# Seeding the expert loop's hand-off semaphores with one initial count and shifting their waits, with new carrier instructions for the increments

A Trainium2 kernel in raw Bass, reviewed for correctness before it was run.

## The reference

~~~python
import jax, jax.numpy as jnp
from jax import lax
import numpy as np
D_MODEL = 1024
BATCH = 1
SEQ = 256
DEPTH = 2
CONV_WIDTH = D_MODEL // 2
CONV_GROUPS = 8
CONV_KERNEL = 31
N_HEADS = 8
HEAD_DIM = 64
N_KV_HEADS = 2
GQA = N_HEADS // N_KV_HEADS
ATTN_WIDTH = N_HEADS * HEAD_DIM
KV_WIDTH = N_KV_HEADS * HEAD_DIM
MIX_WIDTH = CONV_WIDTH + ATTN_WIDTH
N_BRANCH = 3
IN_WIDTH = 2 * CONV_WIDTH + ATTN_WIDTH + 6 * KV_WIDTH + N_HEADS * N_BRANCH
CMP_BLOCK = 32
CMP_STRIDE = 16
CMP_HIDDEN = 256
SEL_BLOCK = 64
SEL_TOPK = 8
WINDOW = 512
Q_BLOCK = 128
FORCE_BONUS = 1e4
NEG_INF = -1e30
D_FF = 2816
N_EXPERTS = 8
TOP_K = 2
D_FF_EXPERT = 3584
N_DENSE = (DEPTH + 1) // 2
N_MOE = DEPTH // 2
EPS = 1e-6
kernel_name = "hymba_conformer_nsa_moe_block"
def rms_norm(x, g):
    xf = x.astype(jnp.float32)
    xf = xf * lax.rsqrt(jnp.mean(xf * xf, axis=-1, keepdims=True) + EPS)
    return (xf * g.astype(jnp.float32)).astype(x.dtype)
def masked_softmax(s, mask):
    s = jnp.where(mask, s.astype(jnp.float32), NEG_INF)
    m = jnp.max(s, axis=-1, keepdims=True)
    p = jnp.where(mask, jnp.exp(s - m), 0.0)
    return p / jnp.maximum(jnp.sum(p, axis=-1, keepdims=True), 1e-30)
def conv_module(val, gate, dw_w, dw_b, ln_g, ln_b):
    B, S, C = val.shape
    u = val * jax.nn.sigmoid(gate)
    u = jnp.pad(u, ((0, 0), (CONV_KERNEL - 1, 0), (0, 0)))
    y = lax.conv_general_dilated(u, dw_w[:, None, :], window_strides=(1,), padding="VALID",
                                 dimension_numbers=("NWC", "WIO", "NWC"),
                                 feature_group_count=C) + dw_b
    yg = y.reshape(B, S, CONV_GROUPS, C // CONV_GROUPS).astype(jnp.float32)
    mu = jnp.mean(yg, axis=-1, keepdims=True)
    var = jnp.mean(jnp.square(yg - mu), axis=-1, keepdims=True)
    yn = ((yg - mu) * lax.rsqrt(var + EPS)).reshape(B, S, C)
    yn = yn * ln_g.astype(jnp.float32) + ln_b.astype(jnp.float32)
    return jax.nn.silu(yn).astype(val.dtype)
def nsa_attention(q, k_cmp, v_cmp, k_sel, v_sel, k_win, v_win, gate_logits, q_g, k_g,
                  pos_k, pos_v, ck_w1, ck_b1, ck_w2, ck_b2, cv_w1, cv_b1, cv_w2, cv_b2):
    dtype = q.dtype
    B, S = q.shape[:2]
    t = jnp.arange(S)
    def heads_kv(a):
        return a.reshape(B, S, N_KV_HEADS, HEAD_DIM).transpose(0, 2, 1, 3)
    qh = rms_norm(q.reshape(B, S, N_KV_HEADS, GQA, HEAD_DIM), q_g).transpose(0, 2, 3, 1, 4)
    qh = qh * (HEAD_DIM ** -0.5)
    ks = rms_norm(heads_kv(k_sel), k_g[1])
    vs = heads_kv(v_sel)
    kw = rms_norm(heads_kv(k_win), k_g[2])
    vw = heads_kv(v_win)
    n_cmp = (S - CMP_BLOCK) // CMP_STRIDE + 1
    c_start = jnp.arange(n_cmp) * CMP_STRIDE
    cidx = c_start[:, None] + jnp.arange(CMP_BLOCK)[None, :]
    def compress(a, pos, w1, b1, w2, b2):
        blk = heads_kv(a)[:, :, cidx] + pos
        blk = blk.reshape(B, N_KV_HEADS, n_cmp, CMP_BLOCK * HEAD_DIM)
        return jax.nn.silu(blk @ w1 + b1) @ w2 + b2
    kc = rms_norm(compress(k_cmp, pos_k, ck_w1, ck_b1, ck_w2, ck_b2), k_g[0])
    vc = compress(v_cmp, pos_v, cv_w1, cv_b1, cv_w2, cv_b2)
    s_c = jnp.einsum("bkgsd,bkcd->bkgsc", qh, kc)
    mask_c = (c_start + CMP_BLOCK - 1)[None, :] <= t[:, None]
    p_c = masked_softmax(s_c, mask_c)
    o_cmp = jnp.einsum("bkgsc,bkcd->bkgsd", p_c.astype(vc.dtype), vc)
    n_sel = S // SEL_BLOCK
    j = jnp.arange(n_sel)
    overlap = ((c_start[:, None] < (j[None, :] + 1) * SEL_BLOCK)
               & (c_start[:, None] + CMP_BLOCK > j[None, :] * SEL_BLOCK)).astype(jnp.float32)
    imp = jnp.einsum("bkgsc,cj->bksj", p_c, overlap)
    cur = (t // SEL_BLOCK)[:, None]
    forced = (j[None, :] == 0) | (j[None, :] == cur) | (j[None, :] == cur - 1)
    causal_blk = j[None, :] * SEL_BLOCK <= t[:, None]
    score = jnp.where(causal_blk, imp + jnp.where(forced, FORCE_BONUS, 0.0), NEG_INF)
    k_eff = min(SEL_TOPK, n_sel)
    _, sel_idx = lax.top_k(score, k_eff)
    n_qb = S // Q_BLOCK
    kblk = ks.reshape(B, N_KV_HEADS, n_sel, SEL_BLOCK, HEAD_DIM)
    vblk = vs.reshape(B, N_KV_HEADS, n_sel, SEL_BLOCK, HEAD_DIM)
    pad = ((0, 0), (0, 0), (WINDOW, 0), (0, 0))
    kw_pad = jnp.pad(kw, pad)
    vw_pad = jnp.pad(vw, pad)
    q_chunks = qh.reshape(B, N_KV_HEADS, GQA, n_qb, Q_BLOCK, HEAD_DIM).transpose(3, 0, 1, 2, 4, 5)
    idx_chunks = sel_idx.reshape(B, N_KV_HEADS, n_qb, Q_BLOCK, k_eff).transpose(2, 0, 1, 3, 4)
    bi = jnp.arange(B)[:, None, None, None]
    hi = jnp.arange(N_KV_HEADS)[None, :, None, None]
    band = jnp.arange(WINDOW + Q_BLOCK)
    def block_step(args):
        qc, ic, n = args
        start = n * Q_BLOCK
        tq = start + jnp.arange(Q_BLOCK)
        kg = kblk[bi, hi, ic]
        vg = vblk[bi, hi, ic]
        kpos = ic[..., None] * SEL_BLOCK + jnp.arange(SEL_BLOCK)
        m_s = (kpos <= tq[:, None, None]).reshape(B, N_KV_HEADS, 1, Q_BLOCK, k_eff * SEL_BLOCK)
        s_s = jnp.einsum("bkgqd,bkqnld->bkgqnl", qc, kg).reshape(
            B, N_KV_HEADS, GQA, Q_BLOCK, k_eff * SEL_BLOCK)
        p_s = masked_softmax(s_s, m_s).reshape(B, N_KV_HEADS, GQA, Q_BLOCK, k_eff, SEL_BLOCK)
        o_s = jnp.einsum("bkgqnl,bkqnld->bkgqd", p_s.astype(vg.dtype), vg)
        kb = lax.dynamic_slice_in_dim(kw_pad, start, WINDOW + Q_BLOCK, axis=2)
        vb = lax.dynamic_slice_in_dim(vw_pad, start, WINDOW + Q_BLOCK, axis=2)
        wpos = start - WINDOW + band
        m_w = ((wpos[None, :] <= tq[:, None]) & (wpos[None, :] > tq[:, None] - WINDOW)
               & (wpos[None, :] >= 0))
        s_w = jnp.einsum("bkgqd,bkjd->bkgqj", qc, kb)
        p_w = masked_softmax(s_w, m_w)
        o_w = jnp.einsum("bkgqj,bkjd->bkgqd", p_w.astype(vb.dtype), vb)
        return o_s, o_w
    o_sel, o_win = lax.map(block_step, (q_chunks, idx_chunks, jnp.arange(n_qb)))
    def unchunk(o):
        return o.transpose(1, 2, 3, 0, 4, 5).reshape(B, N_KV_HEADS, GQA, S, HEAD_DIM)
    g = jax.nn.sigmoid(gate_logits.astype(jnp.float32)).reshape(
        B, S, N_KV_HEADS, GQA, N_BRANCH).transpose(0, 2, 3, 1, 4)
    o = (g[..., 0:1] * o_cmp.astype(jnp.float32) + g[..., 1:2] * unchunk(o_sel).astype(jnp.float32)
         + g[..., 2:3] * unchunk(o_win).astype(jnp.float32))
    return o.transpose(0, 3, 1, 2, 4).reshape(B, S, ATTN_WIDTH).astype(dtype)
def swiglu(h, w1, w3, w2):
    return (jax.nn.silu(h @ w1) * (h @ w3)) @ w2
def moe_swiglu(h, router, w1, w3, w2):
    logits = (h @ router).astype(jnp.float32)
    top_vals, top_idx = lax.top_k(logits, TOP_K)
    top_w = jax.nn.softmax(top_vals, axis=-1)
    combine = jnp.sum(jax.nn.one_hot(top_idx, N_EXPERTS, dtype=jnp.float32) * top_w[..., None], axis=-2)
    y = jnp.zeros(h.shape, jnp.float32)
    for e in range(N_EXPERTS):
        y = y + combine[..., e:e + 1] * swiglu(h, w1[e], w3[e], w2[e]).astype(jnp.float32)
    return y.astype(h.dtype)
def setup_inputs(seed: int = 0) -> dict:
    key = jax.random.key(seed)
    ks = jax.random.split(key, 32)
    def nrm(k, shape, scale):
        return jax.random.normal(k, shape, jnp.float32) * scale
    L, Dh = DEPTH, HEAD_DIM
    return {
        "x": nrm(ks[0], (BATCH, SEQ, D_MODEL), 1.0),
        "attn_norm_g": 1.0 + nrm(ks[1], (L, D_MODEL), 0.02),
        "w_in": nrm(ks[2], (L, D_MODEL, IN_WIDTH), D_MODEL ** -0.5),
        "conv_dw_w": nrm(ks[3], (L, CONV_KERNEL, CONV_WIDTH), CONV_KERNEL ** -0.5),
        "conv_dw_b": nrm(ks[4], (L, CONV_WIDTH), 0.02),
        "conv_ln_g": 1.0 + nrm(ks[5], (L, CONV_WIDTH), 0.02),
        "conv_ln_b": nrm(ks[6], (L, CONV_WIDTH), 0.02),
        "q_norm_g": 1.0 + nrm(ks[7], (L, Dh), 0.02),
        "k_norm_g": 1.0 + nrm(ks[8], (L, N_BRANCH, Dh), 0.02),
        "cmp_pos_k": nrm(ks[9], (L, CMP_BLOCK, Dh), 0.1),
        "cmp_pos_v": nrm(ks[10], (L, CMP_BLOCK, Dh), 0.1),
        "cmp_k_w1": nrm(ks[11], (L, CMP_BLOCK * Dh, CMP_HIDDEN), (CMP_BLOCK * Dh) ** -0.5),
        "cmp_k_b1": nrm(ks[12], (L, CMP_HIDDEN), 0.02),
        "cmp_k_w2": nrm(ks[13], (L, CMP_HIDDEN, Dh), CMP_HIDDEN ** -0.5),
        "cmp_k_b2": nrm(ks[14], (L, Dh), 0.02),
        "cmp_v_w1": nrm(ks[15], (L, CMP_BLOCK * Dh, CMP_HIDDEN), (CMP_BLOCK * Dh) ** -0.5),
        "cmp_v_b1": nrm(ks[16], (L, CMP_HIDDEN), 0.02),
        "cmp_v_w2": nrm(ks[17], (L, CMP_HIDDEN, Dh), CMP_HIDDEN ** -0.5),
        "cmp_v_b2": nrm(ks[18], (L, Dh), 0.02),
        "w_out": nrm(ks[19], (L, MIX_WIDTH, D_MODEL), MIX_WIDTH ** -0.5),
        "ffn_norm_g": 1.0 + nrm(ks[20], (L, D_MODEL), 0.02),
        "dense_w1": nrm(ks[21], (N_DENSE, D_MODEL, D_FF), D_MODEL ** -0.5),
        "dense_w3": nrm(ks[22], (N_DENSE, D_MODEL, D_FF), D_MODEL ** -0.5),
        "dense_w2": nrm(ks[23], (N_DENSE, D_FF, D_MODEL), D_FF ** -0.5),
        "router_w": nrm(ks[24], (N_MOE, D_MODEL, N_EXPERTS), D_MODEL ** -0.5),
        "moe_w1": nrm(ks[25], (N_MOE, N_EXPERTS, D_MODEL, D_FF_EXPERT), D_MODEL ** -0.5),
        "moe_w3": nrm(ks[26], (N_MOE, N_EXPERTS, D_MODEL, D_FF_EXPERT), D_MODEL ** -0.5),
        "moe_w2": nrm(ks[27], (N_MOE, N_EXPERTS, D_FF_EXPERT, D_MODEL), D_FF_EXPERT ** -0.5),
    }
def reference(x, attn_norm_g, w_in, conv_dw_w, conv_dw_b, conv_ln_g, conv_ln_b, q_norm_g, k_norm_g,
              cmp_pos_k, cmp_pos_v, cmp_k_w1, cmp_k_b1, cmp_k_w2, cmp_k_b2,
              cmp_v_w1, cmp_v_b1, cmp_v_w2, cmp_v_b2, w_out, ffn_norm_g,
              dense_w1, dense_w3, dense_w2, router_w, moe_w1, moe_w3, moe_w2):
    sizes = [CONV_WIDTH, CONV_WIDTH, ATTN_WIDTH] + [KV_WIDTH] * 6 + [N_HEADS * N_BRANCH]
    offsets = [int(o) for o in np.cumsum(sizes)[:-1]]
    for layer in range(DEPTH):
        h = rms_norm(x, attn_norm_g[layer])
        z = h @ w_in[layer]
        c_val, c_gate, q, k_c, v_c, k_s, v_s, k_w, v_w, g_log = jnp.split(z, offsets, axis=-1)
        conv_out = conv_module(c_val, c_gate, conv_dw_w[layer], conv_dw_b[layer],
                               conv_ln_g[layer], conv_ln_b[layer])
        attn_out = nsa_attention(q, k_c, v_c, k_s, v_s, k_w, v_w, g_log,
                                 q_norm_g[layer], k_norm_g[layer], cmp_pos_k[layer], cmp_pos_v[layer],
                                 cmp_k_w1[layer], cmp_k_b1[layer], cmp_k_w2[layer], cmp_k_b2[layer],
                                 cmp_v_w1[layer], cmp_v_b1[layer], cmp_v_w2[layer], cmp_v_b2[layer])
        x = x + jnp.concatenate([conv_out, attn_out], axis=-1) @ w_out[layer]
        h = rms_norm(x, ffn_norm_g[layer])
        if layer % 2 == 0:
            i = layer // 2
            x = x + swiglu(h, dense_w1[i], dense_w3[i], dense_w2[i])
        else:
            i = layer // 2
            x = x + moe_swiglu(h, router_w[i], moe_w1[i], moe_w3[i], moe_w2[i])
    return x
_drawn_inputs = setup_inputs
def setup_inputs(seed=0):
    import zlib
    import numpy as np
    out = dict(_drawn_inputs(seed))
    spreads = {}
    factors = {'q_norm_g': 2.689,
     'k_norm_g': 4.149,
     'cmp_pos_k': 3.113,
     'cmp_k_b1': 8.0,
     'cmp_k_b2': 6.557,
     'cmp_v_b1': 2.822,
     'cmp_v_b2': 3.737}
    for name, (base, spread) in spreads.items():
        noise = np.random.default_rng([zlib.crc32(name.encode()), seed]).standard_normal(out[name].shape)
        drawn = base * np.exp(spread * noise) if base else spread * noise
        out[name] = __import__('jax').numpy.asarray(drawn.astype(out[name].dtype))
    for name, factor in factors.items():
        out[name] = (out[name] * factor).astype(out[name].dtype)
    return out
~~~

## The kernel before

This version passed the check below.

Parts that the change does not touch are left out, as marked.

~~~python
from contextlib import ExitStack
import concourse.bass as bass
from concourse import mybir
P = 128
BANK = 512
ALU = mybir.AluOpType
ACT = mybir.ActivationFunctionType
F32 = mybir.dt.float32
I32 = mybir.dt.int32
AX_X = mybir.AxisListType.X
NEG = -1e30
EPS = 1e-6
def hymba_trunk(nc, x, w_in, cmp_k_w1, cmp_v_w1, w_out, dense_w1, dense_w3, dense_w2,
                moe_w1, moe_w3, moe_w2, small, rows, router, out):
    S, D = x.shape
    L = w_in.shape[0]
    CONV = w_out.shape[1] // 2
    HD, KV, G = 64, 2, 4
    H = KV * G
    TAPS = 31
    CMP_BLOCK, CMP_STRIDE = 32, 16
    NCMP = (S - CMP_BLOCK) // CMP_STRIDE + 1
    CPAD = 32
    MC = CPAD + NCMP
    HID = cmp_k_w1.shape[2]
    FD = dense_w1.shape[1]
    E, FE = moe_w1.shape[0], moe_w1.shape[2]
    NT = S // P
    KD = D // P
    NH = D // BANK
    CC = CONV // P
    LP = CMP_BLOCK * HD // P
    ZA = w_in.shape[2] - 2 * CONV
    AW = H * HD
    KC0, VC0, KS0, VS0, KW0, VW0, GL0 = [AW + i * KV * HD for i in range(7)]
    PAD = TAPS - 1
    CAP = P
    PASSES = S // CAP
    FCH = FE // BANK
    FB = BANK // P
    DCH = [min(BANK, FD - c) for c in range(0, FD, BANK)]
    DFB = FD // P
    assert NT == 2 and NH == 2 and S <= 512 and FE % BANK == 0 and FD % P == 0 and L == 2
    sizes = [("attn_g", KD), ("ffn_g", KD), ("conv_w", CC * TAPS), ("conv_b", CC), ("ln_g", CC), ("ln_b", CC),
             ("q_g", 1), ("k_g", 3), ("pos", 2 * LP), ("w2", 2 * (HID // P) * HD)]
# ... lines 46 to 49 left out
    NSM = at
    assert small.shape[2] == NSM
    SLOTS, SLOT = 7, 8 * BANK
# ... lines 53 to 59 left out
    BASE = len(stream)
    place = {key: n for n, key in enumerate(stream)}
    expert_stream = [("e1", 0), ("e3", 0)]
    for c in range(1, FCH):
        expert_stream += [("e1", c), ("e3", c), ("e2", c - 1)]
    expert_stream += [("e2", FCH - 1)]
    XS = len(expert_stream)
    xplace = {key: m for m, key in enumerate(expert_stream)}
    assert XS % SLOTS == 0
    ctx = ExitStack()
    with ctx:
        def sb(name, shape, dt=F32):
            return ctx.enter_context(nc.sbuf_tensor(name, shape, dt))
        def sem(name):
            return ctx.enter_context(nc.semaphore(name))
# ... lines 75 to 90 left out
        minus_half = sb("minus_half", [P, 24])
        ss = sb("ss", [P, 2])
        rms = sb("rms", [P, 2])
        stat = sb("stat", [P, 24])
        rstat = sb("rstat", [P, 24])
# ... lines 96 to 107 left out
        wgt_tab = sb("wgt_tab", [P, NT, PASSES * E + 1])
        mcount = sb("mcount", [P, 2])
        trips_i = sb("trips_i", [P, 1], I32)
        ARENA = 11944
        arena = sb("arena", [P, ARENA])
# ... lines 113 to 153 left out
        bank = [ctx.enter_context(nc.psum_tensor(f"bank{b}", [P, BANK], F32)) for b in range(8)]
# ... lines 155 to 182 left out
        dve_step, act_step = sem("dve_step"), sem("act_step")
        logit_psum, lse_ready, lexp_ready, chosen_ready, pos_psum, trips_ready = (
            sem("logit_psum"), sem("lse_ready"), sem("lexp_ready"), sem("chosen_ready"), sem("pos_psum"),
            sem("trips_ready"))
        h1_full, h3_full, sg_ready, act_ready, down_done, y_drained = (
            sem("h1_full"), sem("h3_full"), sem("sg_ready"), sem("act_ready"), sem("down_done"), sem("y_drained"))
        b7_full, b7_drained, b4_full, b4_drained = (
            sem("b7_full"), sem("b7_drained"), sem("b4_full"), sem("b4_drained"))
        sel_ready, wsel_ready = sem("sel_ready"), sem("wsel_ready")
        trips_done, stored = sem("trips_done"), sem("stored")
        def slot(n):
            return ring[:, n % SLOTS, :]
# ... lines 195 to 236 left out
        NU = len(units)
        group_last = [max(n for n, un in enumerate(units) if un[0] == gi) for gi in range(len(groups))]
        def exp_count(l, n):
            return l * sum(un[5] for un in units) + sum(un[5] for un in units[:n + 1])
        block = ctx.enter_context(nc.Block())
        @block.sync
        def _(sp):
# ... lines 244 to 253 left out
            def stream_expert(j, e, first):
# ... lines 255 to 257 left out
                for m, (kind, c) in enumerate(expert_stream):
                    if m >= SLOTS:
                        pkind, pc = expert_stream[m - SLOTS]
                        sp.wait_ge(read_count(pkind), j * FCH + pc + 1)
                    elif first:
                        sp.wait_ge(*last_read(BASE + m - SLOTS))
                    else:
                        pkind, pc = expert_stream[XS + m - SLOTS]
                        sp.wait_ge(read_count(pkind), j * FCH + (pc + 1 - FCH))
                    dst = expert_view(kind, c)
                    if kind == "e2":
# ... lines 269 to 273 left out
            with sp.Fori(1, E) as j:
                stream_expert(j, j, False)
            sp.wait_ge(trips_ready, 1)
            trips = sp.value_load(trips_i[0:1, 0:1], min_val=E, max_val=PASSES * E)
            with sp.If(trips > E):
                with sp.Fori(E, PASSES * E) as j:
                    stream_expert(j, j - E, False)
            sp.wait_ge(trips_done, 1)
            for i in range(NT):
                sp.dma_start(out[i * P:(i + 1) * P, :], x_sb[:, i, :]).then_inc(stored, 16)
            sp.wait_ge(stored, 16 * NT)
        @block.gpsimd
        def _(pl):
# ... lines 287 to 316 left out
            for l in range(L):
                for m in (2 * l, 2 * l + 1):
                    if m % 2 == 0:
                        pl.wait_ge(ms_ready, m + 1)
                        nc.gpsimd.tensor_tensor(rms[:], ss[:], minus_half[:, 0:NT], ALU.pow).then_inc(rms_ready, 1)
                        pl.wait_ge(stat_ready, l + 1)
                        nc.gpsimd.tensor_tensor(rstat[:], stat[:], minus_half[:], ALU.pow).then_inc(rstat_ready, 1)
# ... lines 324 to 327 left out
                    else:
                        pl.wait_ge(rcstat_ready, l + 1)
                        pl.wait_ge(ms_ready, m + 1)
                        nc.gpsimd.tensor_tensor(rms[:], ss[:], minus_half[:, 0:NT], ALU.pow).then_inc(rms_ready, 1)
        @block.scalar
        def _(sc):
# ... lines 334 to 339 left out
            def square_sums(m):
# ... lines 341 to 344 left out
                for i in range(NT):
                    nc.scalar.activation(hn[:, i, :], x_sb[:, i, :], ACT.Square,
                                         accum_out=ss[:, i:i + 1]).then_inc(ss_ready, 1)
            for l in range(L):
                square_sums(2 * l)
# ... lines 350 to 354 left out
                for n in range(6):
                    c, i = divmod(n, NT)
                    w = min(BANK, ZA - c * BANK)
                    sc.wait_ge(z_psum, 6 * l + n + 1)
                    nc.scalar.copy(z[:, i, c * BANK:c * BANK + w], bank[2 + n][:, 0:w]).then_inc(z_ready, 1)
                sc.wait_ge(z_ready, 6 * l + 6)
                for i in range(NT):
# ... lines 362 to 365 left out
                sc.wait_ge(hidT_psum, l + 1)
                nc.scalar.copy(hidT[:, :, 0:MC],
                               bank[7][:, 0:4 * 2 * CPAD].rearrange("p (a n) -> p a n", a=4)[:, :, 0:MC]) \
                    .then_inc(hidT_ready, 1)
                sc.wait_ge(cmp_psum, 2 * l + 2)
                nc.scalar.copy(vc[0:MC, :], bank[6][0:MC, 0:HD]).then_inc(vc_ready, 1)
                sc.wait_ge(cs_ready, l + 1)
                for i in range(NT):
                    nc.scalar.activation(cp[:, i, :, :, 0:NCMP], cp[:, i, :, :, 0:NCMP], ACT.Exp).then_inc(cexp_ready, 1)
                def evacuate_cpT():
                    sc.wait_ge(cpT_psum, l + 1)
                    for i in range(NT):
                        nc.scalar.copy(cpT[0:2 * CPAD, i, :], bank[6 + i][0:2 * CPAD, :]).then_inc(cpT_ready, 1)
                def evacuate_pT(n):
                    gi, kv, i, b, h0, nh = units[n]
                    sc.wait_ge(pT_psum, NU * l + n + 1)
                    if gi >= 2:
                        sc.wait_ge(o_psum, 4 * l + gi - 1)
                    dst = probsT[:, gi % 2, b, 0:i + 1, h0 * P:(h0 + nh) * P]
                    src = bank[2 + n % 2][:].rearrange("p (k n) -> p k n", k=i + 1)
                    nc.scalar.copy(dst, src).then_inc(pT_ready, 1)
                def evacuate_o(gi):
                    kv, i = groups[gi]
                    sc.wait_ge(o_psum, 4 * l + gi + 1)
                    r = slice(kv * HD, (kv + 1) * HD)
                    nc.scalar.copy(mixT[r, CC:CC + G, i * P:(i + 1) * P],
                                   bank[4 + i][r, :].rearrange("p (g t) -> p g t", g=G)).then_inc(mix_ready, 1)
                for n in range(NU + 1):
                    if n < NU:
                        gi, kv, i, b, h0, nh = units[n]
                        keys = (i + 1) * P
                        sc.wait_ge(s_ready, NU * l + n + 1)
                        if n >= 2:
                            sc.wait_ge(pT_psum, NU * l + n - 1)
                        for h in range(nh):
                            nc.scalar.activation(probs[:, n % 2, h * keys:(h + 1) * keys],
                                                 scores[:, n % 2, h * keys:(h + 1) * keys], ACT.Exp,
                                                 bias=negmax[:, n % 2, h:h + 1],
                                                 accum_out=psumr[:, n % 2, h:h + 1]).then_inc(exp_ready, 1)
                    if n == 0:
                        evacuate_cpT()
                    if n >= 1:
                        evacuate_pT(n - 1)
                        for gi in range(len(groups)):
                            if n - 1 == group_last[gi] + 1:
                                evacuate_o(gi)
                evacuate_o(len(groups) - 1)
                sc.wait_ge(var_ready, 2 * (l + 1))
                nc.scalar.activation(sq[:, 0:CC * S], sq[:, 0:CC * S], ACT.Sqrt).then_inc(std_ready, 1)
                sc.wait_ge(yn_ready, l + 1)
                for c in range(CC):
                    nc.scalar.activation(mixT[:, c, :], y[:, c, :], ACT.Silu, scale=p_(l, "ln_g", c),
                                         bias=p_(l, "ln_b", c)).then_inc(conv_mix, 1)
                square_sums(2 * l + 1)
                if l == 0:
                    for f in range(DFB):
                        sc.wait_ge(ffn_psum, f + 1)
                        if f >= 4:
                            sc.wait_ge(dact_ready, f - 3)
                        nc.scalar.activation(dsg[:, f % 4, :], bank[4 + f % 4][:, 0:S], ACT.Silu).then_inc(dsg_ready, 1)
            sc.wait_ge(lse_ready, 1)
            nc.scalar.activation(rv[:, 3, :], rv[:, 2, :], ACT.Exp).then_inc(lexp_ready, 1)
            sc.wait_ge(trips_ready, 1)
            trips = sc.value_load(trips_i[0:1, 0:1], min_val=E, max_val=PASSES * E)
            with sc.Fori(0, trips) as j:
                def gate_silu(c):
                    sc.wait_ge(h1_full, j * FCH + c + 1)
                    sc.wait_ge(act_ready, j * FCH + max(c - 1, 0))
                    nc.scalar.activation(sg[:, c % 2, :], bank[c % 2][:], ACT.Silu).then_inc(sg_ready, 1)
                def drain_transposes(c):
                    sc.wait_ge(b4_full, j * (FCH + 2) + c + 1)
                    if c >= 2:
                        sc.wait_ge(down_done, j * FCH + c - 1)
                    nc.scalar.copy(actT[:, c % 2, :], bank[4][:]).then_inc(b4_drained, 1)
                gate_silu(0)
                for c in range(1, FCH):
                    gate_silu(c)
                    drain_transposes(c - 1)
                    if c == 3:
                        sc.wait_ge(b7_full, j * 5 + 3)
                        nc.scalar.copy(wselT[:], bank[7][:, 0:S]).then_inc(b7_drained, 1)
                drain_transposes(FCH - 1)
                sc.wait_ge(down_done, (j + 1) * FCH)
                for n in range(NH):
                    nc.scalar.copy(ye[:, n * BANK:(n + 1) * BANK], bank[5 + n][:]).then_inc(y_drained, 1)
        @block.vector
        def _(dv):
            steps = [0]
            def link(ins):
                steps[0] += 1
                ins.then_inc(dve_step, 1)
                dv.wait_ge(dve_step, steps[0])
            V = nc.vector
            def p_(l, name, i=0, n=1):
                return par[:, l, col[name] + i:col[name] + i + n]
            dv.wait_ge(par_loaded, 48)
            dv.wait_ge(const_ready, 7)
            dv.wait_ge(pads_ready, 2)
            def normalise(m):
                l, ffn = divmod(m, 2)
                dv.wait_ge(ss_ready, NT * (m + 1))
                V.tensor_scalar(ss[:], ss[:], 1.0 / D, EPS, ALU.mult, ALU.add).then_inc(ms_ready, 1)
                dv.wait_ge(rms_ready, m + 1)
                for i in range(NT):
                    V.tensor_scalar(hn[:, i, :], x_sb[:, i, :], rms[:, i:i + 1], None, ALU.mult).then_inc(hn_ready, 1)
                gain = p_(l, "ffn_g" if ffn else "attn_g", 0, KD)
                for q in range(4):
                    i, h = divmod(q, 2)
                    dv.wait_ge(hT_psum, 4 * m + q + 1)
                    V.tensor_tensor(hT[:, 4 * h:4 * h + 4, i * P:(i + 1) * P],
                                    bank[4 + q][:].rearrange("p (k t) -> p k t", k=4),
                                    gain[:, 4 * h:4 * h + 4].unsqueeze(2).to_broadcast([P, 4, P]),
                                    ALU.mult).then_inc(hT_ready, 1)
            def add_to_x(b, i, n):
                part = x_sb[:, i, n * BANK:(n + 1) * BANK]
                return V.tensor_tensor(part, part, bank[b][:], ALU.add)
            conv_n = [0]
            for l in range(L):
# ... lines 484 to 555 left out
                def masked_scores(n):
# ... lines 557 to 562 left out
                    link(V.tensor_tensor(s3, bank[n % 2][:].rearrange("p (h k) -> p h k", h=nh),
                                         causal[:, 2 * P - keys:].unsqueeze(1).to_broadcast([P, nh, keys]), ALU.add))
                    V.tensor_reduce(negmax[:, n % 2, 0:nh], s3, AX_X, ALU.max, negate=True).then_inc(s_ready, 1)
                dv.wait_ge(cmp_psum, 2 * l + 1)
                link(V.tensor_copy(kcn[0:MC, 0, :], bank[5][0:MC, 0:HD]))
# ... lines 568 to 579 left out
                for kv in range(KV):
                    cps = bank[6 + kv][:, 0:NT * G * CPAD].rearrange("p (i g c) -> p i g c", i=NT, g=G)
                    for i in range(NT):
                        link(V.tensor_tensor(cp[:, i, :, kv, 0:NCMP], cps[:, i, :, 0:NCMP],
                                             cneg[:, i, :].unsqueeze(1).to_broadcast([P, G, NCMP]), ALU.add))
                link(V.tensor_reduce(cmx[:], cflat, AX_X, ALU.max))
                V.tensor_tensor(cflat, cflat, cmx[:].unsqueeze(2).to_broadcast([P, NT * H, NCMP]),
                                ALU.subtract).then_inc(cs_ready, 1)
# ... lines 588 to 592 left out
                link(V.tensor_reduce(csum[:], cflat, AX_X, ALU.add))
                link(V.tensor_scalar(csum[:], csum[:], 1e-30, None, ALU.max))
                link(V.reciprocal(csum[:], csum[:]))
                dv.wait_ge(gates_ready, NT * (l + 1))
# ... lines 597 to 631 left out
                V.tensor_tensor(yf, yf, sq[:, 0:CC * S], ALU.mult).then_inc(yn_ready, 1)
                for n in range(NH):
                    for i in range(NT):
                        dv.wait_ge(wo_psum, 4 * l + 2 * n + i + 1)
                        add_to_x(2 * n + i, i, n).then_inc(x_ready, 1)
                normalise(2 * l + 1)
                if l == 0:
                    for f in range(DFB):
                        dv.wait_ge(dsg_ready, f + 1)
                        if f >= 4:
                            dv.wait_ge(ffn_down, f - 3)
                        V.tensor_tensor(dactT[:, f % 4, :], dsg[:, f % 4, :], bank[4 + f % 4][:, S:2 * S],
                                        ALU.mult).then_inc(dact_ready, 1)
                    dv.wait_ge(dense_psum, 1)
                    for n in range(NH):
                        for i in range(NT):
                            add_to_x(2 * n + i, i, n).then_inc(x_ready, 1)
            def r_(a):
                return rt[:, a]
            def bc(v):
                return v.unsqueeze(2).to_broadcast([P, NT, E])
            dv.wait_ge(logit_psum, 1)
            link(V.tensor_copy(r_(0), bank[0][:, 0:NT * E].rearrange("p (i e) -> p i e", i=NT)))
            def first_max(logit, top, onehot, tmp, idx):
                link(V.tensor_reduce(top, r_(logit), AX_X, ALU.max))
                link(V.tensor_tensor(r_(tmp), r_(logit), bc(top), ALU.is_equal))
                link(V.scalar_tensor_tensor(out=r_(tmp), in0=r_(tmp), scalar=-float(E), in1=eidx[:],
                                            op0=ALU.mult, op1=ALU.add))
                link(V.tensor_reduce(idx, r_(tmp), AX_X, ALU.min))
                link(V.tensor_scalar(idx, idx, float(E), None, ALU.add))
                link(V.tensor_tensor(r_(onehot), eidx[:], bc(idx), ALU.is_equal))
            first_max(0, rv[:, 0, :], 1, 2, rv[:, 4, :])
            link(V.scalar_tensor_tensor(out=r_(3), in0=r_(1), scalar=-3e38, in1=r_(0), op0=ALU.mult, op1=ALU.add))
            first_max(3, rv[:, 1, :], 4, 2, rv[:, 5, :])
            V.tensor_tensor(rv[:, 2, :], rv[:, 1, :], rv[:, 0, :], ALU.subtract).then_inc(lse_ready, 1)
            V.tensor_tensor(r_(5), r_(1), r_(4), ALU.add).then_inc(chosen_ready, 1)
            dv.wait_ge(lexp_ready, 1)
            link(V.tensor_scalar(rv[:, 6, :], rv[:, 3, :], 1.0, None, ALU.add))
            link(V.reciprocal(rv[:, 6, :], rv[:, 6, :]))
            link(V.tensor_tensor(rv[:, 7, :], rv[:, 6, :], rv[:, 3, :], ALU.mult))
            link(V.tensor_tensor(r_(6), r_(1), bc(rv[:, 6, :]), ALU.mult))
            link(V.tensor_tensor(r_(7), r_(4), bc(rv[:, 7, :]), ALU.mult))
            for q in range(PASSES):
                link(V.tensor_tensor(wgt_tab[:, :, q * E:(q + 1) * E], r_(6), r_(7), ALU.add))
            dv.wait_ge(pos_psum, 1)
            link(V.tensor_scalar(r_(8), r_(5), float(4 * S), -float(4 * S), ALU.mult, ALU.add))
            link(V.tensor_tensor(pos_tab[:, :, 0:E], r_(8), bank[1][:, 0:NT * E].rearrange("p (i e) -> p i e", i=NT),
                                 ALU.add))
            for q in range(1, PASSES):
                link(V.tensor_scalar(pos_tab[:, :, q * E:(q + 1) * E], pos_tab[:, :, 0:E], -float(q * CAP), None,
                                     ALU.add))
            link(V.memset(pos_tab[:, :, PASSES * E:], -1.0))
            link(V.tensor_reduce(mcount[:, 0:1], bank[1][:, NT * E:NT * E + E], AX_X, ALU.max))
            link(V.tensor_scalar(mcount[:, 0:1], mcount[:, 0:1], float(CAP), float(E), ALU.is_gt, ALU.mult))
            link(V.tensor_scalar(mcount[:, 0:1], mcount[:, 0:1], float(E), None, ALU.add))
            V.tensor_copy(trips_i[:], mcount[:, 0:1]).then_inc(trips_ready, 1)
            def select(j):
                for i in range(NT):
                    last = V.tensor_scalar(sel[:, i, :], iota_f[:], pos_tab[:, i, bass.ds(j, 1)], None, ALU.is_equal)
                    last.then_inc(sel_ready, 1)
            def drain_gather(h, count):
                dv.wait_ge(b7_full, count)
                V.tensor_tensor(xeT[:, 4 * h:4 * h + 4, :], bank[7][:].rearrange("p (k s) -> p k s", k=4),
                                p_(1, "ffn_g", 4 * h, 4).unsqueeze(2).to_broadcast([P, 4, CAP]),
                                ALU.mult).then_inc(b7_drained, 1)
            select(0)
            drain_gather(0, 1)
            drain_gather(1, 2)
            dv.wait_ge(trips_ready, 1)
            trips = dv.value_load(trips_i[0:1, 0:1], min_val=E, max_val=PASSES * E)
            with dv.Fori(0, trips) as j:
                for i in range(NT):
                    V.tensor_scalar(wsel[:, i, :], iota_f[:], pos_tab[:, i, bass.ds(j, 1)],
                                    wgt_tab[:, i, bass.ds(j, 1)], ALU.is_equal, ALU.mult).then_inc(wsel_ready, 1)
                for c in range(FCH):
                    dv.wait_ge(sg_ready, j * FCH + c + 1)
                    dv.wait_ge(h3_full, j * FCH + c + 1)
                    if c >= 2:
                        dv.wait_ge(b4_full, j * (FCH + 2) + c - 1)
                    V.tensor_tensor(act[:, c % 2, :], sg[:, c % 2, :], bank[2 + c % 2][:],
                                    ALU.mult).then_inc(act_ready, 1)
                    if c == 3:
                        select(j + 1)
                drain_gather(0, j * 5 + 4)
                drain_gather(1, j * 5 + 5)
                for q in range(2 * NT):
                    i, n = divmod(q, 2)
                    if q % 2 == 0:
                        dv.wait_ge(b7_full, j * 5 + 6 + q // 2)
                        add_to_x(7, i, n).then_inc(b7_drained, 1)
                    else:
                        dv.wait_ge(b4_full, j * (FCH + 2) + FCH + 1 + q // 2)
                        add_to_x(4, i, n).then_inc(b4_drained, 1)
            dv.wait_ge(b7_drained, trips * 5 + 2)
            dv.wait_ge(b4_drained, trips * (FCH + 2))
            V.memset(mcount[:], 0.0).then_inc(trips_done, 1)
        @block.tensor
        def _(pe):
            T = nc.tensor
            pe.wait_ge(const_ready, 7)
            pe.wait_ge(par_loaded, 48)
            def transpose_rows(m):
                for i in range(NT):
                    pe.wait_ge(hn_ready, NT * m + i + 1)
                    for h in range(2):
                        for k in range(4):
                            last = T.transpose(bank[4 + 2 * i + h][:, k * P:(k + 1) * P],
                                               hn[:, i, (4 * h + k) * P:(4 * h + k + 1) * P], ident[:])
                        last.then_inc(hT_psum, 1)
                pe.wait_ge(hT_ready, 4 * (m + 1))
            def product(dst, lhs, rhs, chunks):
                for n, k in enumerate(chunks):
                    last = T.matmul(dst, lhs(k), rhs(k), start=(n == 0), stop=(n == len(chunks) - 1))
                return last
            for l in range(L):
                transpose_rows(2 * l)
                wait_static(pe, "win", l, 0)
                wait_static(pe, "win", l, 1)
                for c in range(CC):
                    if c >= 2:
                        pe.wait_ge(u_ready, CC * l + c - 1)
                    for half in range(2):
                        w = view("win", l, half)
                        last = product(bank[c % 2][:, half * S:(half + 1) * S],
                                       lambda k: w[:, k, c * P:(c + 1) * P], lambda k: hT[:, k, :], range(KD))
                    last.then_inc(glu_psum, 1)
                for n in range(6):
                    c, i = divmod(n, NT)
                    if i == 0:
                        wait_static(pe, "win", l, 2 + c)
                    w = view("win", l, 2 + c)
                    product(bank[2 + n][:, 0:w.shape[2]], lambda k: hT[:, k, i * P:(i + 1) * P],
                            lambda k: w[:, k, :], range(KD)).then_inc(z_psum, 1)
                pe.wait_ge(zdup_ready, NT * (l + 1))
                for a in range(2):
                    for kv in range(KV):
                        for i in range(NT):
                            last = T.transpose(bank[3 + a][:, kv * S + i * P:kv * S + (i + 1) * P],
                                               zdup[:, i, 2 * a + kv].rearrange("p e d -> p (e d)"), ident[:])
                    last.then_inc(zdup_psum, 1)
                pe.wait_ge(qkn_ready, 8 * (l + 1))
                for i in range(NT):
                    for g in range(G):
# ... lines 775 to 880 left out
                pe.wait_ge(conv_mix, CC * (l + 1))
                for n in range(NH):
                    wait_static(pe, "wout", l, n)
                    w = view("wout", l, n)
# ... lines 885 to 888 left out
                if l == 0:
# ... lines 890 to 898 left out
                            last = product(bank[4 + f % 4][:, half * S:(half + 1) * S],
                                           lambda k: w[:, k, j * P:(j + 1) * P], lambda k: hT[:, k, :], range(KD))
                        last.then_inc(ffn_psum, 1)
                    def down(f):
                        c, j = divmod(f, FB)
                        if j == 0:
                            wait_static(pe, "d2", l, c)
                        pe.wait_ge(dact_ready, f + 1)
                        w = view("d2", l, c)
                        for n in range(NH):
                            for i in range(NT):
                                last = T.matmul(bank[2 * n + i][:], dactT[:, f % 4, i * P:(i + 1) * P],
                                                w[:, j, n * BANK:(n + 1) * BANK], start=(f == 0), stop=(f == DFB - 1))
                        last.then_inc(ffn_down, 1)
                    up(0)
                    for f in range(1, DFB):
                        up(f)
                        down(f - 1)
                    down(DFB - 1)
                    pe.wait_ge(ffn_down, DFB)
                    T.transpose(bank[7][:, 0:P], ident[:], ident[:]).then_inc(dense_psum, 1)
            for i in range(NT):
                last = product(bank[0][:, i * E:(i + 1) * E], lambda k: hT[:, k, i * P:(i + 1) * P],
                               lambda k: router_sb[:, k, :], range(KD))
            last.then_inc(logit_psum, 1)
            pe.wait_ge(chosen_ready, 1)
            chosen = rt[:, 5]
            T.matmul(bank[1][:, 0:E], before[:], chosen[:, 0, :], start=True, stop=True)
            T.matmul(bank[1][:, E:2 * E], ones[:], chosen[:, 0, :], start=True, stop=False)
            T.matmul(bank[1][:, E:2 * E], before[:], chosen[:, 1, :], start=False, stop=True)
            T.matmul(bank[1][:, 2 * E:3 * E], ones[:], chosen[:, 0, :], start=True, stop=False)
            T.matmul(bank[1][:, 2 * E:3 * E], ones[:], chosen[:, 1, :], start=False, stop=True).then_inc(pos_psum, 1)
            def gather(h):
                for k in range(4):
                    kk = 4 * h + k
                    for i in range(NT):
                        last = T.matmul(bank[7][:, k * CAP:(k + 1) * CAP], hn[:, i, kk * P:(kk + 1) * P],
                                        sel[:, i, :], start=(i == 0), stop=(i == NT - 1))
                last.then_inc(b7_full, 1)
            pe.wait_ge(sel_ready, NT)
            gather(0)
            pe.wait_ge(b7_drained, 1)
            gather(1)
            pe.wait_ge(trips_ready, 1)
            trips = pe.value_load(trips_i[0:1, 0:1], min_val=E, max_val=PASSES * E)
            with pe.Fori(0, trips) as j:
                def up(c):
                    pe.wait_ge(act_ready, j * FCH + max(c - 1, 0))
                    for kind, b, full in (("e1", c % 2, h1_full), ("e3", 2 + c % 2, h3_full)):
                        wait_expert(pe, kind, c, j)
                        w = expert_view(kind, c)
                        product(bank[b][:], lambda k: xeT[:, k, :], lambda k: w[:, k, :], range(KD)).then_inc(full, 1)
                def down(c):
                    pe.wait_ge(act_ready, j * FCH + c + 1)
                    pe.wait_ge(b4_drained, j * (FCH + 2) + c)
                    for k in range(FB):
                        last = T.transpose(bank[4][:, k * P:(k + 1) * P], act[:, c % 2, k * P:(k + 1) * P], ident[:])
                    last.then_inc(b4_full, 1)
                    if c == 0:
                        pe.wait_ge(y_drained, j * NH)
                    wait_expert(pe, "e2", c, j)
                    pe.wait_ge(b4_drained, j * (FCH + 2) + c + 1)
                    w = expert_view("e2", c)
                    for k in range(FB):
                        for n in range(NH):
                            last = T.matmul(bank[5 + n][:], actT[:, c % 2, k * P:(k + 1) * P],
                                            w[:, k, n * BANK:(n + 1) * BANK],
                                            start=(c == 0 and k == 0), stop=(c == FCH - 1 and k == FB - 1))
                    last.then_inc(down_done, 1)
                pe.wait_ge(b7_drained, j * 5 + 2)
                up(0)
                for c in range(1, FCH):
                    up(c)
                    if c == FCH - 1:
                        pe.wait_ge(sel_ready, (j + 2) * NT)
                        pe.wait_ge(b7_drained, j * 5 + 3)
                        gather(0)
                    down(c - 1)
                    if c == 2:
                        pe.wait_ge(wsel_ready, (j + 1) * NT)
                        for i in range(NT):
                            last = T.transpose(bank[7][:, i * P:(i + 1) * P], wsel[:, i, :], ident[:])
                        last.then_inc(b7_full, 1)
                pe.wait_ge(b7_drained, j * 5 + 4)
                gather(1)
                down(FCH - 1)
                pe.wait_ge(y_drained, (j + 1) * NH)
                pe.wait_ge(b7_drained, j * 5 + 5)
                for q in range(2 * NT):
                    i, n = divmod(q, 2)
                    b, full = ((7, b7_full), (4, b4_full))[q % 2]
                    if q == 1:
                        pe.wait_ge(b4_drained, j * (FCH + 2) + FCH)
                    if q == 2:
                        pe.wait_ge(b7_drained, j * 5 + 6)
                    if q == 3:
                        pe.wait_ge(b4_drained, j * (FCH + 2) + FCH + 1)
                    T.matmul(bank[b][:], wselT[:, i * P:(i + 1) * P], ye[:, n * BANK:(n + 1) * BANK],
                             start=True, stop=True).then_inc(full, 1)
def kernel(**inputs):
    import numpy as np
    import concourse.bacc as bacc
    from concourse import mybir as mb
    from concourse.bass_utils import run_bass_kernel_spmd
    a = {name: np.asarray(v) for name, v in inputs.items()}
    B, S, D = a["x"].shape
    L, P = a["w_in"].shape[0], 128
    HD, KV, G = 64, 2, 4
    def cols(v):
        return v.reshape(L, -1, P).transpose(0, 2, 1)
    def both(v):
        return np.concatenate([v, v], axis=2).transpose(0, 2, 1)
    def positions(v):
        return v.reshape(L, -1, 2, HD).transpose(0, 2, 3, 1).reshape(L, P, -1)
    def second(v):
        return v.reshape(L, -1, P, HD).transpose(0, 2, 1, 3).reshape(L, P, -1)
    taps = a["conv_dw_w"].transpose(0, 2, 1)
    small = np.concatenate([
        cols(a["attn_norm_g"]), cols(a["ffn_norm_g"]),
        taps.reshape(L, -1, P, taps.shape[2]).transpose(0, 2, 1, 3).reshape(L, P, -1),
        cols(a["conv_dw_b"]), cols(a["conv_ln_g"]), cols(a["conv_ln_b"]),
        both(a["q_norm_g"][:, None, :]), both(a["k_norm_g"]),
        positions(a["cmp_pos_k"]), positions(a["cmp_pos_v"]),
        second(a["cmp_k_w2"]), second(a["cmp_v_w2"])], axis=2)
    rows = np.concatenate([a["cmp_k_b1"], a["cmp_v_b1"], a["cmp_k_b2"], a["cmp_v_b2"]], axis=1)
    wo = a["w_out"]
    half = wo.shape[1] // 2
    att = wo[:, half:].reshape(L, KV, G, HD, D).transpose(0, 2, 1, 3, 4).reshape(L, half, D)
    w_out = np.concatenate([wo[:, :half], att], axis=1)
    args = [("x", a["x"][0]), ("w_in", a["w_in"]), ("cmp_k_w1", a["cmp_k_w1"]), ("cmp_v_w1", a["cmp_v_w1"]),
            ("w_out", w_out), ("dense_w1", a["dense_w1"][0]), ("dense_w3", a["dense_w3"][0]),
            ("dense_w2", a["dense_w2"][0]), ("moe_w1", a["moe_w1"][0]), ("moe_w3", a["moe_w3"][0]),
            ("moe_w2", a["moe_w2"][0]), ("small", small), ("rows", rows), ("router", a["router_w"][0])]
    nc = bacc.Bacc("TRN2", target_bir_lowering=False, num_devices=1)
    arrays, aps = {}, []
    for name, v in args:
        v = np.ascontiguousarray(v)
        arrays["in_" + name] = v
        aps.append(nc.dram_tensor("in_" + name, v.shape, mb.dt.from_np(v.dtype), kind="ExternalInput").ap())
    out = nc.dram_tensor("out_0", (S, D), mb.dt.float32, kind="ExternalOutput").ap()
    hymba_trunk(nc, *aps, out)
    r = run_bass_kernel_spmd(nc, [arrays], core_ids=[0])
    return r.results[0]["out_0"].reshape(B, S, D)
~~~

## The change

The change gives `act_ready`, `b4_drained` and `y_drained` one starting increment each before the expert loop, so that no wait in the first trip asks for a count of zero. Every later wait on the three semaphores is raised by one to match. The seeds ride on small spare instructions: two memsets of `mcount` on the Vector engine and a one-column copy on the Scalar engine. The closing `trips_done` signal moves to a memset of the trip-count tile, which is no longer needed at that point.

~~~diff
--- before.py
+++ after.py
@@ -424,14 +424,15 @@
                             sc.wait_ge(dact_ready, f - 3)
                         nc.scalar.activation(dsg[:, f % 4, :], bank[4 + f % 4][:, 0:S], ACT.Silu).then_inc(dsg_ready, 1)
             sc.wait_ge(lse_ready, 1)
             nc.scalar.activation(rv[:, 3, :], rv[:, 2, :], ACT.Exp).then_inc(lexp_ready, 1)
+            nc.scalar.copy(ss[:, 0:1], rms[:, 0:1]).then_inc(y_drained, 1)
             sc.wait_ge(trips_ready, 1)
             trips = sc.value_load(trips_i[0:1, 0:1], min_val=E, max_val=PASSES * E)
             with sc.Fori(0, trips) as j:
                 def gate_silu(c):
                     sc.wait_ge(h1_full, j * FCH + c + 1)
-                    sc.wait_ge(act_ready, j * FCH + max(c - 1, 0))
+                    sc.wait_ge(act_ready, j * FCH + max(c - 1, 0) + 1)
                     nc.scalar.activation(sg[:, c % 2, :], bank[c % 2][:], ACT.Silu).then_inc(sg_ready, 1)
                 def drain_transposes(c):
                     sc.wait_ge(b4_full, j * (FCH + 2) + c + 1)
                     if c >= 2:
@@ -684,8 +685,9 @@
             link(V.tensor_reduce(mcount[:, 0:1], bank[1][:, NT * E:NT * E + E], AX_X, ALU.max))
             link(V.tensor_scalar(mcount[:, 0:1], mcount[:, 0:1], float(CAP), float(E), ALU.is_gt, ALU.mult))
             link(V.tensor_scalar(mcount[:, 0:1], mcount[:, 0:1], float(E), None, ALU.add))
             V.tensor_copy(trips_i[:], mcount[:, 0:1]).then_inc(trips_ready, 1)
+            dv.wait_ge(trips_ready, 1)
             def select(j):
                 for i in range(NT):
                     last = V.tensor_scalar(sel[:, i, :], iota_f[:], pos_tab[:, i, bass.ds(j, 1)], None, ALU.is_equal)
                     last.then_inc(sel_ready, 1)
@@ -693,8 +695,10 @@
                 dv.wait_ge(b7_full, count)
                 V.tensor_tensor(xeT[:, 4 * h:4 * h + 4, :], bank[7][:].rearrange("p (k s) -> p k s", k=4),
                                 p_(1, "ffn_g", 4 * h, 4).unsqueeze(2).to_broadcast([P, 4, CAP]),
                                 ALU.mult).then_inc(b7_drained, 1)
+            V.memset(mcount[:, 0:1], 0.0).then_inc(act_ready, 1)
+            V.memset(mcount[:, 1:2], 0.0).then_inc(b4_drained, 1)
             select(0)
             drain_gather(0, 1)
             drain_gather(1, 2)
             dv.wait_ge(trips_ready, 1)
@@ -722,10 +726,10 @@
                     else:
                         dv.wait_ge(b4_full, j * (FCH + 2) + FCH + 1 + q // 2)
                         add_to_x(4, i, n).then_inc(b4_drained, 1)
             dv.wait_ge(b7_drained, trips * 5 + 2)
-            dv.wait_ge(b4_drained, trips * (FCH + 2))
-            V.memset(mcount[:], 0.0).then_inc(trips_done, 1)
+            dv.wait_ge(b4_drained, trips * (FCH + 2) + 1)
+            V.memset(trips_i[:, 0:1], 0).then_inc(trips_done, 1)
         @block.tensor
         def _(pe):
             T = nc.tensor
             pe.wait_ge(const_ready, 7)
@@ -942,23 +946,23 @@
             pe.wait_ge(trips_ready, 1)
             trips = pe.value_load(trips_i[0:1, 0:1], min_val=E, max_val=PASSES * E)
             with pe.Fori(0, trips) as j:
                 def up(c):
-                    pe.wait_ge(act_ready, j * FCH + max(c - 1, 0))
+                    pe.wait_ge(act_ready, j * FCH + max(c - 1, 0) + 1)
                     for kind, b, full in (("e1", c % 2, h1_full), ("e3", 2 + c % 2, h3_full)):
                         wait_expert(pe, kind, c, j)
                         w = expert_view(kind, c)
                         product(bank[b][:], lambda k: xeT[:, k, :], lambda k: w[:, k, :], range(KD)).then_inc(full, 1)
                 def down(c):
-                    pe.wait_ge(act_ready, j * FCH + c + 1)
-                    pe.wait_ge(b4_drained, j * (FCH + 2) + c)
+                    pe.wait_ge(act_ready, j * FCH + c + 2)
+                    pe.wait_ge(b4_drained, j * (FCH + 2) + c + 1)
                     for k in range(FB):
                         last = T.transpose(bank[4][:, k * P:(k + 1) * P], act[:, c % 2, k * P:(k + 1) * P], ident[:])
                     last.then_inc(b4_full, 1)
                     if c == 0:
-                        pe.wait_ge(y_drained, j * NH)
+                        pe.wait_ge(y_drained, j * NH + 1)
                     wait_expert(pe, "e2", c, j)
-                    pe.wait_ge(b4_drained, j * (FCH + 2) + c + 1)
+                    pe.wait_ge(b4_drained, j * (FCH + 2) + c + 2)
                     w = expert_view("e2", c)
                     for k in range(FB):
                         for n in range(NH):
                             last = T.matmul(bank[5 + n][:], actT[:, c % 2, k * P:(k + 1) * P],
@@ -981,19 +985,19 @@
                         last.then_inc(b7_full, 1)
                 pe.wait_ge(b7_drained, j * 5 + 4)
                 gather(1)
                 down(FCH - 1)
-                pe.wait_ge(y_drained, (j + 1) * NH)
+                pe.wait_ge(y_drained, (j + 1) * NH + 1)
                 pe.wait_ge(b7_drained, j * 5 + 5)
                 for q in range(2 * NT):
                     i, n = divmod(q, 2)
                     b, full = ((7, b7_full), (4, b4_full))[q % 2]
                     if q == 1:
-                        pe.wait_ge(b4_drained, j * (FCH + 2) + FCH)
+                        pe.wait_ge(b4_drained, j * (FCH + 2) + FCH + 1)
                     if q == 2:
                         pe.wait_ge(b7_drained, j * 5 + 6)
                     if q == 3:
-                        pe.wait_ge(b4_drained, j * (FCH + 2) + FCH + 1)
+                        pe.wait_ge(b4_drained, j * (FCH + 2) + FCH + 2)
                     T.matmul(bank[b][:], wselT[:, i * P:(i + 1) * P], ye[:, n * BANK:(n + 1) * BANK],
                              start=True, stop=True).then_inc(full, 1)
 def kernel(**inputs):
     import numpy as np
~~~

## The check

The check is the build for the chip, then a run in the instruction-level simulator with its race detector on. The run must end, and the outputs must be finite and agree with the reference within bounds. The ways it can end:

A. it passes
B. a data race: two accesses to the same memory (SBUF, PSUM or DRAM) that nothing orders, a PSUM bank conflict among them
C. a semaphore race: a wait that different increments can meet, or an increment or clear that is not ordered with a wait and can change what the wait sees
D. deadlock or hang: instructions wait on each other for ever, whether the build finds the cycle, the simulator stops, or the run times out
E. NaN or inf turns up in an output or on the way
F. wrong values: finite, but they differ from the reference by more than the check allows
G. a read of memory that was never written or still holds another tile's data, or an access out of bounds
H. the build refuses the kernel: no space, an operand or instruction that the hardware rules do not allow, or a check of the builder such as low-precision accumulation
I. the chip stops the program with an error

## The review, before the run

**Seed counts**
- `act_ready` is incremented only by the Vector engine: one seed, then FCH = 7 per trip. All three waits move: `gate_silu`, `up`, and `down` (now `j * FCH + c + 2`). At j=0, c=0, `up` needs 1, which the seed gives. `down(0)` needs 2, which is the seed plus the first product. Safe.
- `y_drained` is incremented only by the Scalar engine: one seed, then NH = 2 per trip. Both PE waits gain one. Safe.
- `b4_drained` has two incrementing engines, so a mixed wait is the suspicion. PE's first `down(0)` waits for 1, which only the seed can supply. The Scalar engine's first increment needs `b4_full >= 1`, which PE posts after that wait.
- Within a trip, the q=1 wait is 9j+8: the seed, the earlier trips and this trip's 7 copies. The q=3 wait is 9j+9, and the final wait is 9·trips+1. The Vector increments follow `b4_full`, so the order is fixed.
- Weight-slot release goes through `read_count`. Its body is not shown, but its counts fit the unseeded completion semaphores.

**Deadlock**
- The Vector seeds are posted before `select(0)`, and the Scalar seed before its loop. Neither depends on the loop. Safe.

**Carrier operands**
- `nc.scalar.copy(ss[:, 0:1], rms[:, 0:1])` follows `lse_ready`. The last GpSimd power reads `ss` and writes `rms`, then posts `rms_ready`. The Vector engine waits for that before the normalisation that leads to `lse_ready`. Nothing uses `ss` later. Safe.
- `V.memset(mcount[:, 0:1], 0.0)` overwrites the source of the `trips_i` copy. The added `dv.wait_ge(trips_ready, 1)` waits for that copy to complete. Column 1 has no reader. Safe.

**The final memset, the least trusted place**
- The old carrier wrote `mcount`, which only the Vector engine touches. The new one is `V.memset(trips_i[:, 0:1], 0).then_inc(trips_done, 1)`. `trips_i[0:1, 0:1]` is read through `value_load` by four engines, so each read must be ordered before this write.
- Vector: its own load precedes its loop. Safe.
- Scalar: its load precedes the in-loop copies that raise `b4_drained`, on which the memset waits. Safe.
- PE: its load precedes the `b4_full` increments that the Vector engine waits on. Safe.
- Sync: the load sits after `with sp.Fori(1, E) as j: stream_expert(j, j, False)`, so after the last DMA of expert 7 has been issued. If `trips == E`, the `sp.If(trips > E)` body is skipped and the next Sync step is `sp.wait_ge(trips_done, 1)`.
- Sync therefore posts nothing between its load and that wait. The chain to the memset is last DMA, weights landed, PE, Scalar and Vector, then `b7_drained` and `b4_drained`. It leaves Sync at the DMA issue, before the load.
- `trips_ready` orders the first write of `trips_i` before the load. It does not order the load before the second write.
- `trips` equals E unless some expert gets more than CAP = 128 of the 256 tokens. With top-2 of 8 the mean is 64, so the second pass is very unlikely to run. If it did run, its DMAs would be issued after the load and would order it.
- In time the load should run well before the memset, so the values should be right. The fault is a missing edge: a Sync read and a Vector write of the same four bytes with nothing between them. A race detector that follows semaphore edges should report it. The doubt is whether it tracks register loads from SBUF.

**Other**
- An int32 memset of zero on an int32 tile is legal, and so are the [P,1] float memsets. Shapes stay in bounds and all seed sources are written. The arithmetic of the output path is unchanged.

Chances: A 26, B 63, C 4, D 2, E 0.5, F 1.5, G 1, H 1.5, I 0.5

Forecast: B

## The result

The version failed with a data race.

~~~text
RaceCondition: Single-core race (core 0)
WRITE(trips_i) without proper synchronization with prior op READ(trips_i) which is SP_sequencer instruction #368, but this WRITE is only synchronized with SP_sequencer instructions through #365.
Prior Instruction I-280 :  SP TensorLoad wait:S[trips_ready]>=1 out=[R[SP_tmp_load_trips_i_279]] in=[dt.int32@trips_i_set:[[1, 1], [1, 1]]] 
Current Instruction I-2269 : DVE Memset wait:S[b4_drained]>=R[DVE_tmp_2266] out=[dt.int32@trips_i_set:[[1, 128], [1, 1]]] mode=Const constant=0  update:S[trips_done]++1
~~~

## The repair

A later version passed the same check. Against the failing version:

~~~diff
--- before.py
+++ after.py
@@ -722,19 +722,19 @@
                     i, n = divmod(q, 2)
                     if q % 2 == 0:
                         dv.wait_ge(b7_full, j * 5 + 6 + q // 2)
                         add_to_x(7, i, n).then_inc(b7_drained, 1)
                     else:
                         dv.wait_ge(b4_full, j * (FCH + 2) + FCH + 1 + q // 2)
                         add_to_x(4, i, n).then_inc(b4_drained, 1)
             dv.wait_ge(b7_drained, trips * 5 + 2)
             dv.wait_ge(b4_drained, trips * (FCH + 2) + 1)
-            V.memset(trips_i[:, 0:1], 0).then_inc(trips_done, 1)
+            V.memset(cmx[:], 0.0).then_inc(trips_done, 1)
         @block.tensor
         def _(pe):
             T = nc.tensor
             pe.wait_ge(const_ready, 7)
             pe.wait_ge(par_loaded, 48)
             def transpose_rows(m):
                 for i in range(NT):
                     pe.wait_ge(hn_ready, NT * m + i + 1)
                     for h in range(2):
~~~

## Why

**The fault.** `trips_i` was written once and then read by four engines. The change gave it a second write at the end of the Vector block: `V.memset(trips_i[:, 0:1], 0).then_inc(trips_done, 1)`. A second write needs every earlier read to be ordered before it, and the Sync engine's read is not.

Sync code order is as follows:

1. `with sp.Fori(1, E) as j: stream_expert(j, j, False)` issues the remaining first-pass expert weights.
2. `sp.wait_ge(trips_ready, 1)`.
3. `trips = sp.value_load(trips_i[0:1, 0:1], ...)`, the tool's I-280.
4. `with sp.If(trips > E):` with the second-pass stream inside.
5. `sp.wait_ge(trips_done, 1)`.

The memset (I-2269) follows two waits, on `b7_drained` and `b4_drained`. Those counts depend on PE, Scalar and Vector work, and that work depends on weights Sync loaded. The chain therefore leaves Sync at a DMA of step 1, which is before the load of step 3.

If the body of step 4 is skipped, Sync posts no increment between the load and its wait on `trips_done`. That wait is met by the memset's own increment, so it orders Sync after the memset and not the reverse.

`trips_ready` does not help. It orders the `tensor_copy` into `trips_i` before the load, and says nothing about a later write.

The message says the same. The read is "SP_sequencer instruction #368", and the write is "only synchronized with SP_sequencer instructions through #365". The known ordering stops three Sync instructions short of the load.

If the second pass runs (`trips` is 16), its DMAs are issued after the load, and the last trips need them. That path would carry the missing edge. The report therefore fits a run with `trips` equal to E, though the message does not print the value.

The other three loads have edges by the code. The Vector engine's own load precedes its loop. The Scalar and PE loads precede in-loop increments on which the Vector engine waits. The tool names only the Sync read.

**The repair.** One line changes: the carrier becomes `V.memset(cmx[:], 0.0).then_inc(trips_done, 1)`. `trips_i` again has a single writer, ahead of `trips_ready`, so no read can conflict with a later write.

In the lines shown, `cmx` is written and read only by the Vector engine, in the compressed-attention softmax, and is dead by the end. The repaired version passed. This is a cure, because the conflicting write is gone. It adds no edge from the Sync load and needs none.

**Not involved.** The seeds on `act_ready`, `b4_drained` and `y_drained`, the waits raised by one, the Scalar copy into `ss`, the two `mcount` memsets and the added `dv.wait_ge(trips_ready, 1)` all stay in the repaired version, which passed. The old carrier, `V.memset(mcount[:], 0.0)`, had also passed, since `mcount` has no reader on another engine in the lines shown and the Vector engine had waited on `trips_ready` for its own last read of it, the `tensor_copy` into `trips_i`.

**Not settled.** Which Sync instruction is #365 is not printed. The bodies of `wait_expert` and `read_count` and the DMA lines of `stream_expert` are left out, so the exact link by which the chain leaves Sync is inferred.

## On a chip

By the code, harm to the output is unlikely: the race is open only when `trips` equals E, and a late Sync load would then read 0, for which `trips > E` is false, just as for E. The load is also due once `trips_ready` is met and Sync has issued the last first-pass weights, and those weights must still land and be used before the last trip can end. Nothing shown says what a loaded value below `min_val=E` would do, and unsynchronised access by two engines is in general a real hazard (the Trainium skill, "Trainium Architecture — The Big Picture").

## The review in hindsight

The review forecast B and named the pair the tool reported. The deciding step was to take the new carrier's operand, list every engine that reads it, and look for an increment each posts after its read. For Sync it found none: "Sync therefore posts nothing between its load and that wait." It also separated the two orders: "`trips_ready` orders the first write of `trips_i` before the load. It does not order the load before the second write."

Its main doubt was whether the detector "tracks register loads from SBUF". The report lists the load as an SP TensorLoad with `trips_i` as input, so it does.

One step could have gone further. It judged the values right from timing alone. The branch `sp.If(trips > E)` shows more: on the only path where the race is open, a late read of 0 takes the same branch.

## What to carry to other kernels

When a spare instruction is chosen to carry a semaphore increment, its output is a real write. List every earlier reader and writer of that buffer, register loads included, and look for what orders each before the new write; across engines that is an increment, posted once the access has completed, that leads to the new write. The increment that announced the data orders the first write before the reads that wait on it; by itself it does not order those reads before a second write. Check the path on which a conditional body is skipped, since the ordering increments may exist only inside it.
